# Issue order and buffering around the split-weight products: deferred weight preparation, pinned matmul order, double-buffered gate/up tiles and a split final store

A Trainium2 kernel in Tile, reviewed for correctness before it was run.

## The reference

~~~python
import math
import jax, jax.numpy as jnp
from jax import lax
import numpy as np
D_MODEL = 2048
BATCH = 1
SEQ = 512
DEPTH = 1
N_META = 16
ATTN_WIDTH = D_MODEL // 2
CONV_WIDTH = D_MODEL - ATTN_WIDTH
HEAD_DIM = 128
N_ATTN_HEADS = ATTN_WIDTH // HEAD_DIM
CONV_K = 3
D_FF = -(-(8 * D_MODEL) // (3 * 256)) * 256
Q_BLOCK = 128
IN_COLS = 3 * ATTN_WIDTH + 3 * CONV_WIDTH
EPS = 1e-6
kernel_name = "hymba_stickbreak_shortconv_swiglu"
def _rmsnorm(x, g):
    xf = x.astype(jnp.float32)
    y = xf * lax.rsqrt(jnp.mean(xf * xf, axis=-1, keepdims=True) + EPS)
    return (y * g.astype(jnp.float32)).astype(x.dtype)
def _stick_breaking_block(q_blk, k_ctx, v_ctx, q_start):
    nq = q_blk.shape[1]
    nk = k_ctx.shape[1]
    z = jnp.einsum('bqhd,bkhd->bhqk', q_blk.astype(jnp.float32),
                   k_ctx.astype(jnp.float32)) / math.sqrt(HEAD_DIM)
    qpos = q_start + jnp.arange(nq)
    kpos = jnp.arange(nk)
    causal = kpos[None, :] < qpos[:, None]
    log_beta = jax.nn.log_sigmoid(z)
    log_keep = jnp.where(causal, jax.nn.log_sigmoid(-z), 0.0)
    log_pass = lax.cumsum(log_keep, axis=3, reverse=True) - log_keep
    w = jnp.where(causal, jnp.exp(log_beta + log_pass), 0.0)
    o = jnp.einsum('bhqk,bkhd->bqhd', w, v_ctx.astype(jnp.float32))
    return o.astype(q_blk.dtype)
def _stick_breaking_attention(q, k, v):
    bounds = [(0, N_META)] + [(N_META + i * Q_BLOCK, N_META + (i + 1) * Q_BLOCK)
                              for i in range(SEQ // Q_BLOCK)]
    outs = [_stick_breaking_block(q[:, s:e], k[:, :e], v[:, :e], s) for s, e in bounds]
    return jnp.concatenate(outs, axis=1)
def _causal_dwconv(u, w):
    rhs = w[:, None, :].astype(u.dtype)
    return lax.conv_general_dilated(
        u, rhs, window_strides=(1,), padding=[(CONV_K - 1, 0)],
        dimension_numbers=('NWC', 'WIO', 'NWC'), feature_group_count=u.shape[-1])
def setup_inputs(seed: int = 0) -> dict:
    key = jax.random.key(seed)
    ks = jax.random.split(key, 16)
    f32 = jnp.float32
    def gain(k, shape):
        return 1.0 + 0.02 * jax.random.normal(k, shape, f32)
    return {
        "x": jax.random.normal(ks[0], (BATCH, SEQ, D_MODEL), f32),
        "meta_tokens": jax.random.normal(ks[1], (N_META, D_MODEL), f32),
        "g_mix": gain(ks[2], (DEPTH, D_MODEL)),
        "w_in": jax.random.normal(ks[3], (DEPTH, D_MODEL, IN_COLS), f32) * D_MODEL ** -0.5,
        "g_q": gain(ks[4], (DEPTH, HEAD_DIM)),
        "g_k": gain(ks[5], (DEPTH, HEAD_DIM)),
        "conv_w": jax.random.normal(ks[6], (DEPTH, CONV_K, CONV_WIDTH), f32) * CONV_K ** -0.5,
        "g_attn_out": gain(ks[7], (DEPTH, ATTN_WIDTH)),
        "g_conv_out": gain(ks[8], (DEPTH, CONV_WIDTH)),
        "w_out": jax.random.normal(ks[9], (DEPTH, D_MODEL, D_MODEL), f32) * D_MODEL ** -0.5,
        "g_ffn": gain(ks[10], (DEPTH, D_MODEL)),
        "w_gate": jax.random.normal(ks[11], (DEPTH, D_MODEL, D_FF), f32) * D_MODEL ** -0.5,
        "w_up": jax.random.normal(ks[12], (DEPTH, D_MODEL, D_FF), f32) * D_MODEL ** -0.5,
        "w_down": jax.random.normal(ks[13], (DEPTH, D_FF, D_MODEL), f32) * D_FF ** -0.5,
    }
def reference(x, meta_tokens, g_mix, w_in, g_q, g_k, conv_w, g_attn_out, g_conv_out,
              w_out, g_ffn, w_gate, w_up, w_down):
    b = x.shape[0]
    meta = jnp.broadcast_to(meta_tokens.astype(x.dtype)[None], (b, N_META, D_MODEL))
    h = jnp.concatenate([meta, x], axis=1)
    L = h.shape[1]
    for l in range(DEPTH):
        n = _rmsnorm(h, g_mix[l])
        p = n @ w_in[l]
        q, k, v, gb, gc, u = jnp.split(
            p, np.cumsum([ATTN_WIDTH, ATTN_WIDTH, ATTN_WIDTH, CONV_WIDTH, CONV_WIDTH]), axis=-1)
        q = _rmsnorm(q.reshape(b, L, N_ATTN_HEADS, HEAD_DIM), g_q[l])
        k = _rmsnorm(k.reshape(b, L, N_ATTN_HEADS, HEAD_DIM), g_k[l])
        v = v.reshape(b, L, N_ATTN_HEADS, HEAD_DIM)
        o_attn = _stick_breaking_attention(q, k, v).reshape(b, L, ATTN_WIDTH)
        o_conv = gb * _causal_dwconv(gc * u, conv_w[l])
        o = jnp.concatenate([_rmsnorm(o_attn, g_attn_out[l]),
                             _rmsnorm(o_conv, g_conv_out[l])], axis=-1)
        h = h + o @ w_out[l]
        n2 = _rmsnorm(h, g_ffn[l])
        h = h + (jax.nn.silu(n2 @ w_gate[l]) * (n2 @ w_up[l])) @ w_down[l]
    return h[:, N_META:]
_drawn_inputs = setup_inputs
def setup_inputs(seed=0):
    import zlib
    import numpy as np
    out = dict(_drawn_inputs(seed))
    spreads = {}
    factors = {'g_q': 8.0, 'g_k': 8.0, 'g_attn_out': 5.297, 'g_conv_out': 5.618, 'g_ffn': 5.113}
    for name, (base, spread) in spreads.items():
        noise = np.random.default_rng([zlib.crc32(name.encode()), seed]).standard_normal(out[name].shape)
        drawn = base * np.exp(spread * noise) if base else spread * noise
        out[name] = __import__('jax').numpy.asarray(drawn.astype(out[name].dtype))
    for name, factor in factors.items():
        out[name] = (out[name] * factor).astype(out[name].dtype)
    return out
~~~

## The kernel before

This version passed the check below.

Parts that the change does not touch are left out, as marked.

~~~python
import math
from contextlib import ExitStack
import concourse.bass as bass
import concourse.tile as tile
from concourse import mybir
from concourse.masks import make_identity
from concourse._compat import with_exitstack
F32 = mybir.dt.float32
F32R = mybir.dt.float32r
AF = mybir.ActivationFunctionType
ALU = mybir.AluOpType
PSUM = bass.MemoryType.PSUM
P = 128
D = 2048
SEQ = 512
META = 16
L = META + SEQ
HEADS = 8
FF = 5632
KT = D // P
FT = FF // P
CHUNKS = (4, 6, 6, 6)
T2 = SEQ // 2
EPS = 1e-6
Q0 = [0, 112, 240, 368, 496]
@with_exitstack
def hybrid_layer(ctx: ExitStack, tc: tile.TileContext, xT, w_in, w_out, w_gu, w_down, vecs, out):
    nc = tc.nc
    ve, sc, gp, pe = nc.vector, nc.scalar, nc.gpsimd, nc.tensor
    def open_pool(name, bufs=1, **kw):
        return tc.alloc_tile_pool(name=name, bufs=bufs, reuse_waits="tile", **kw)
    keep = ctx.enter_context(tc.tile_pool(name="keep", bufs=1))
# ... lines 33 to 41 left out
    def t512(cols=SEQ, tag="t", bufs=6):
        n_tmp[0] += 1
        return tmp.tile([P, cols], F32, tag=tag, bufs=bufs, name=f"tmp{n_tmp[0]}")
    def small(name):
        return sm.tile([P, 512], F32, tag="sm", name=name)
    vec = keep.tile([P, 75], F32, name="vec")
# ... lines 48 to 53 left out
    ones = const.tile([P, P], F32, name="ones")
    ve.memset(ones, 1.0)
    one = const.tile([P, 1], F32, name="one")
# ... lines 57 to 60 left out
    ident = const.tile([P, P], F32, name="ident")
    make_identity(nc, ident)
    later = const.tile([P, P], F32, name="later")
# ... lines 64 to 67 left out
    carry = const.tile([P, P], F32R, name="carry")
    ve.tensor_copy(carry, later)
    ve.tensor_copy(carry[0:1, :], ones[0:1, :])
    ones_r = keep.tile([P, P], F32R, name="ones_r")
    ve.tensor_copy(ones_r, ones)
    later_r = const.tile([P, P], F32R, name="later_r")
    ve.tensor_copy(later_r, later)
    gq_s = const.tile([P, 1], F32, name="gq_s")
    ve.tensor_scalar(gq_s, g_q, 1.0 / math.sqrt(P), None, ALU.mult)
    acc_h = hpool.tile([P, SEQ], F32, name="acc_h")
    hpool.tile([P, 24], F32, name="pad_h")
    sw_in = sw.tile([P, 6 * 8 * P], F32, name="sw_in")
    sw_split = sw.tile([P, 6 * 8 * P], F32R, name="sw_split")
    def w_place(t, n, i):
        return t[:, i * n * P : (i + 1) * n * P]
    FIRST = ((0, 2), (2, 4), (4, 8), (8, 12), (12, 16))
    CB = 2
    OUT_TILES = [k + 8 * half for k in range(8) for half in (1, 0)]
    groups_w = [
        [w_in[c, b] for c in (16, *(c + j for j in range(1, HEADS) for c in (8, 0, 16)), 32, 40, *range(24, 24 + CB)) for b in range(2)],
        [w_out[OUT_TILES[2 * i + t], b] for i in range(KT // 2) for t, b in (((0, 0), (1, 0), (0, 1), (1, 1)) if not i else ((0, 0), (0, 1), (1, 0), (1, 1)))],
    ]
    assert all(len(g) % 4 == 0 for g in groups_w)
    pairs = []
    for j in range(1, HEADS):
        pairs.append((8, [w_in[c + j, b] for b in range(2) for c in (32, 40)]))
        if j >= CB and j % 2:
            pairs.append((8, [w_in[c, b] for b in range(2) for c in (23 + j, 24 + j)]))
    CONV = len(pairs)
    def gate_up(f):
        return 8, [w_gu[n, f, k] for k in range(2) for n in range(2)]
    def two_down(j, n):
        return 2 * n, [
            w_down[4 * j + m : 4 * j + m + 3 : 2, k, :, : n * P].rearrange("t p c -> p t c") for k in range(2) for m in range(2)
        ]
    for f in range(FT):
        pairs.append(gate_up(f))
    k0 = CHUNKS[0]
    for j in range(KT // 4):
        pairs.append(two_down(j, k0))
    for n in CHUNKS[1:]:
        for j in range(KT // 2):
            pairs.append((n, [w_down[2 * j + m, k][:, k0 * P : (k0 + n) * P] for k in range(2) for m in range(2)]))
        k0 += n
    QUADS = ("11", "12", "22", "21")
    SIX = CONV + FT + KT // 4
    pieces = [("first", a, b) for a, b in FIRST for _ in range(2)]
    n_first = len(pieces)
    pieces += [("wide", 0, i) for i in range(len(groups_w[0]))]
    pieces += [("pair", i, s) for i in range(CONV) for s in range(7)]
    pieces += [("wide", 1, i) for i in range(len(groups_w[1]))]
    pieces += [("pair", i, s) for i in range(CONV, len(pairs)) for s in range(7)]
    quads, sums, split_w, used, wide, raws = {}, {}, [], [0], {}, []
    S_AHEAD = 2
    latest = [None]
    def load_first(i):
        _, a, b = pieces[i]
        at = w_place(sw_in, 8, 2 + (i + 1) % 2 * 2 + a // 8)
        raws.append(at[:, a % 8 * P : (a % 8 + b - a) * P])
        src = w_in[i % 2 * -8 + 8, a // 8][:, a % 8 * P : (a % 8 + b - a) * P]
        tc.keep_in_program_order(nc.sync.dma_start(raws[i], src))
    def quad_place(i, q):
        m = QUADS.index(q)
        return w_place(sw_in, pairs[i][0], m if i < SIX else (4 * (i - SIX) + m) % 6)
    def load_quad(i, q):
        if i < len(pairs):
            n, srcs = pairs[i]
            quads[i, q] = quad_place(i, q)
            src, dst = srcs[("11", "12", "21", "22").index(q)], quads[i, q]
            if len(src.shape) == 3:
                dst = dst.rearrange("p (t c) -> p t c", t=2)
            nc.sync.dma_start(dst, src)
    def load_wide(g, i):
        if i < len(groups_w[g]):
            wide[g, i] = w_place(sw_in, 8, i % 4)
            return nc.sync.dma_start(wide[g, i], groups_w[g][i])
        load_quad((0, CONV)[g], QUADS[i % 4])
    def load_next(i, q):
        m = QUADS.index(q)
        if i == CONV - 1:
            load_wide(1, m)
        elif i < SIX:
            load_quad(i + 1, q)
            if i + 1 == SIX and m == 3:
                load_quad(SIX + 1, QUADS[0])
        else:
            load_quad(i + 1 + (m + 2) // 4, QUADS[(m + 2) % 4])
    def split_quad(src, n, half=None):
        if half is None:
            at = (len(split_w) + 1) % (S_AHEAD + 1) * 16 * P
            hi, lo = (sw_split[:, at + i * n * P : at + (i + 1) * n * P] for i in range(2))
        else:
            at = half * 8 * P
            hi, lo = (sw_split[:, at + i * 4 * P : at + (i * 4 + n) * P] for i in range(2))
        sc.copy(hi, src)
        latest[0] = ve.tensor_tensor(lo, src, hi.bitcast(F32), ALU.subtract)
        split_w.append((hi, lo))
    def add_quads(i, name, a, b):
        n = pairs[i][0]
        sums[name] = w_place(sw_in, n, (4 if n == 8 else 6) + ((name == "t3") ^ i % 2))
        return ve.tensor_tensor(sums[name], a, b, ALU.add)
    def add_t3(i, b):
        t3 = add_quads(i, "t3", b["12"], b["22"])
        if i == CONV + 1:
            tc.keep_in_program_order(t3)
        load_next(i, "12")
    def add_last(i, b):
        ve.tensor_tensor(sums["t2"], sums["t2"], b["21"], ALU.add)
        load_next(i, "21")
    FIRST_ORDER = (5, 0, 1, 2, 3, 4, 6)
    def prepare():
        kind, i, s = pieces[len(split_w)]
        with tc.high_priority():
            if kind == "first":
                at = len(split_w)
                split_quad(raws[at], s - i, at % 6)
                if at + 1 == n_first:
                    for i in (2, 3):
                        tc.keep_in_program_order(load_wide(0, i))
                return
            if kind == "wide":
                split_quad(wide[i, s], 8)
                load_wide(i, s + 4)
                return
            n, swapped = pairs[i][0], i in (0, CONV)
            if swapped:
                s = FIRST_ORDER[s]
            b = {q: quads[i, q] for q in ("11", "12", "21", "22") if (i, q) in quads}
            if s == 0:
                split_quad(b["11"], n)
                t1 = add_quads(i, "t1", b["11"], b["12"])
                if i == CONV + 1:
                    tc.keep_in_program_order(t1)
                load_next(i, "11")
            elif s == 1:
                split_quad(sums["t1"], n)
                sums["t2"] = sums["t1"]
                latest[0] = ve.tensor_tensor(sums["t2"], sums["t2"], b["22"], ALU.add)
                if not swapped:
                    add_t3(i, b)
            elif s == 2:
                split_quad(sums["t2"], n)
                if swapped:
                    with tc.issue_after(latest[0].ins):
                        add_t3(i, b)
            elif s == 3:
                split_quad(b["22"], n)
                load_next(i, "22")
            elif s == 4:
                split_quad(sums["t3"], n)
            elif s == 5:
                split_quad(b["21"], n)
                if not swapped:
                    add_last(i, b)
            else:
                if swapped:
                    with tc.issue_after(latest[0].ins):
                        add_last(i, b)
                split_quad(sums["t2"], n)
                if i + 1 == SIX:
                    load_quad(SIX + 1, QUADS[1])
    def next_w():
        ahead = max(min(n_first, used[0] + 6), used[0] + 1 + S_AHEAD)
        if used[0] < n_first:
            ahead = min(ahead, n_first + 1)
        while len(split_w) < min(len(pieces), ahead):
            if n_first < len(split_w) <= n_first + S_AHEAD:
                with tc.issue_after(read_q0[3].ins):
                    prepare()
            else:
                prepare()
        used[0] += 1
        return split_w[used[0] - 1]
    waiting = []
    def after(k_tiles, work):
        waiting.append([k_tiles, work])
    def tick():
        for w in waiting:
            w[0] -= 1
        while any(w[0] <= 0 for w in waiting):
            w = next(w for w in waiting if w[0] <= 0)
            waiting.remove(w)
            w[1]()
    def product_steps(parts, acts, n):
        k, last = 0, n - 1
        while k <= last:
            hi, lo = next_w()
            ws = [(hi[:, a : a + P], lo[:, a : a + P]) for a in range(0, hi.shape[-1], P)]
            for n_part, (ps, a, b) in enumerate(parts):
                for i, (wh, wl) in enumerate(ws):
                    ah, al = acts[k + i]
                    pe.matmul(ps, wh, ah[:, a:b], start=k + i == 0, stop=False)
                    pe.matmul(ps, wh, al[:, a:b], start=False, stop=False)
                    pe.matmul(ps, wl, ah[:, a:b], start=False, stop=k + i == last)
                    if (n_part * len(ws) + i + 1) % len(parts) == 0:
                        tick()
            k += len(ws)
            yield
    def product(parts, acts):
        for _ in product_steps(parts, acts, len(acts)):
            pass
    def split(hi, lo, src, eng=ve):
        return sc.copy(hi, src), eng.tensor_tensor(lo, src, hi.bitcast(F32), ALU.subtract)
    def rsqrt(dst, v, n, y=None, t=None, eng=ve, times=None):
        y = t512(n, "r", 3) if y is None else y
        t = t512(n, "r", 3) if t is None else t
        sc.activation(y[:, :n], v, AF.Ln)
        sc.activation(y[:, :n], y[:, :n], AF.Exp, scale=-0.5)
        last = sc.activation(t[:, :n], y[:, :n], AF.Square)
        if times is not None:
            eng.tensor_tensor(y[:, :n], y[:, :n], times, ALU.mult)
        eng.scalar_tensor_tensor(t[:, :n], t[:, :n], -0.5, v, ALU.mult, ALU.mult)
        eng.scalar_tensor_tensor(dst, t[:, :n], 1.5, y[:, :n], ALU.add, ALU.mult)
        return last
    def square_sum(acc, src, first, s=None, eng=gp):
        if first:
            sc.activation(acc, src, AF.Square)
        else:
            s = t512(src.shape[-1], "r", 3)[:, : src.shape[-1]] if s is None else s
            sc.activation(s, src, AF.Square)
            eng.tensor_tensor(acc, acc, s, ALU.add)
    dram = ctx.enter_context(tc.tile_pool(name="dram", bufs=1, space=bass.MemoryType.DRAM))
    accp = open_pool("accp")
    xpool = open_pool("xpool", KT, side="right")
    H = L // 2
    n_tiles = [npool.tile([P, 2, L + 48], F32R, name=f"n{k}")[:, :, 40:] for k in range(KT)]
    n_parts = [[t[:, part] for part in range(2)] for t in n_tiles]
    npool.tile([P, 52], F32, name="pad_n")
    n_hl = []
    accs = [rpool.tile([P, L], F32, name=f"acc_x{i}") for i in range(2)]
    acc = accs[0]
    ms, r, eps_r2, r2 = accs[1], rpool.tile([P, L], F32, name="r"), accs[1], acc
# ... lines 300 to 309 left out
    def load_x(k):
        xts.append(xpool.tile([P, L], F32, tag="xt", name=f"xt{k}"))
# ... lines 312 to 327 left out
    def parts_of_all(ps):
        return [(ps[:, 0, T2:], 0, T2), (ps[:, 1, : L - T2], T2, L)]
    def two(t):
        return t.rearrange("p (a b) -> p a b", a=2)
    def read_qk(ps, g, cols):
# ... lines 333 to 337 left out
    pk0 = pp.tile([P, 2, 512], F32, tag="pp", name="pk0")
    pq0 = pp.tile([P, 2, 512], F32, tag="pp", name="pq0")
# ... lines 340 to 367 left out
    kns = [apool.tile([P, 640], F32, name=f"kn{i}") for i in range(1)]
    for t in kns:
        gp.memset(t[:, L:640], 0.0)
    for tag, n in (("kh", 384), ("kl", 384), ("sh", L), ("sl", L), ("qn", SEQ), ("qh", SEQ), ("ql", SEQ), ("bh", 288), ("bl", 288), ("sp", 1344)):
        apool.tile([P, n], F32 if tag in ("qn", "sp") else F32R, tag=tag, name=f"first_{tag}")
    accp.tile([P, 48], F32, name="pad_acc")
    acc_c = accp.tile([P, SEQ], F32, name="acc_c")
    acc_a = accp.tile([P, SEQ], F32, name="acc_a")
    stpool = open_pool("stpool")
    N = T2 + 2
    C0 = META - 2
    mix_dram = dram.tile([P, 4, 8, 2 * N], F32R, name="mix_dram")
    MIX_AT = (1, 2, 0, 3)
    xpool2 = open_pool("xpool2")
    oa_dram = [dram.tile([P, 2, SEQ], F32R, name=f"oa_dram{h}") for h in range(HEADS)]
    def stage(name):
        return stpool.tile([P, 4 * N], F32R, tag="st_o", bufs=2, name=name)
    xs = {}
    def load_mix(k):
        xs[k] = xpool2.tile([P, 4, N], F32, tag="x", name=f"x_mix{k}")
# ... lines 388 to 403 left out
    def qk_norm(read, dst, parts_of, name):
        raw, s, cols = read[:3]
        sh = apool.tile([P, L], F32R, tag="sh", name=f"sh_{name}")[:, :cols]
        sl = apool.tile([P, L], F32R, tag="sl", name=f"sl_{name}")[:, :cols]
# ... lines 408 to 422 left out
    SEG = [(0, 512), (512, 912), (912, 1344)]
    def head(h):
        if h:
            pk = pp.tile([P, 2, 512], F32, tag="pp", name=f"pk{h}")
# ... lines 427 to 429 left out
        kh = apool.tile([P, 384], F32R, tag="kh", name=f"kh{h}")
        kl = apool.tile([P, 384], F32R, tag="kl", name=f"kl{h}")
        after(8 if h else 19, qk_norm(read, kn[:, :L], (kh, kl, 384), f"k{h}"))
        if h:
            load_mix(h - 1)
            pq = pp.tile([P, 2, 512], F32, tag="pp", name=f"pq{h}")
            product([(pq[:, 0, :], META, L)], n_hl)
        read = read_qk(pq[:, 0, :], gq_s, SEQ) if h else read_q0
        qn = apool.tile([P, SEQ], F32, tag="qn", name=f"qn{h}")
        qh = apool.tile([P, SEQ], F32R, tag="qh", name=f"qh{h}")
        ql = apool.tile([P, SEQ], F32R, tag="ql", name=f"ql{h}")
        after(9 if h else 22, qk_norm(read, qn, (qh, ql, SEQ), f"q{h}"))
        pv = pp.tile([P, 2, 512], F32, tag="pp", name=f"pv{h}")
# ... lines 443 to 447 left out
    def attend(h, kn, kh, kl, qn, qh, ql, vt):
# ... lines 449 to 452 left out
        vh = apool.tile([P, 384], F32R, tag="vh", name=f"vh{h}")
        vl = apool.tile([P, 384], F32R, tag="vl", name=f"vl{h}")
        v32 = apool.tile([P, 256], F32, tag="v32", name=f"v32{h}")
# ... lines 456 to 469 left out
        lw = apool.tile([P, 1344], F32, tag="lw", name=f"lw{h}")
        sp = apool.tile([P, 1344], F32, tag="sp", name=f"sp{h}")
        lb = apool.tile([P, 1344], F32, tag="lb", name=f"lb{h}")
# ... lines 473 to 481 left out
        for s in (2, 1, 0):
# ... lines 483 to 490 left out
            th = apool.tile([P, b - a], F32R, tag=f"th{s}", name=f"sph{h}_{s}")
            tl = apool.tile([P, b - a], F32R, tag=f"tl{s}", name=f"spl{h}_{s}")
            split(th, tl, sp[:, a:b])
            hl[s] = (th, tl)
            if s == 2:
# ... lines 496 to 500 left out
                bh = apool.tile([P, 288], F32R, tag="bh", name=f"bh{h}")
                bl = apool.tile([P, 288], F32R, tag="bl", name=f"bl{h}")
# ... lines 503 to 505 left out
        def sums(s):
# ... lines 507 to 523 left out
            ve.tensor_tensor(lb[:, a:b], lb[:, a:b], c[:, : b - a], ALU.subtract)
            sc.activation(lw[:, a:b], lb[:, a:b], AF.Exp)
            causal(lw, s)
            n = (512, 400, 272)[s]
            th = apool.tile([P, b - a], F32R, tag=f"th{s}", name=f"wh{h}_{s}")
            tl = apool.tile([P, b - a], F32R, tag=f"tl{s}", name=f"wl{h}_{s}")
            split(th[:, :n], tl[:, :n], lw[:, a : a + n])
            ws[s] = (th[:, :n], tl[:, :n])
            if s == 0:
                after(11, lambda: mix(ws))
        def mix(ws):
            o = small(f"o{h}")
            for b in range(3):
                kk, q0 = slice(b * P, (b + 1) * P), Q0[b]
                th, tl = ws[b]
                pe.matmul(o[:, q0:], vh[:, kk], th, start=b == 0, stop=False)
                pe.matmul(o[:, q0:], vh[:, kk], tl, start=False, stop=False)
                pe.matmul(o[:, q0:], vl[:, kk], th, start=False, stop=False)
            pe.matmul(o[:, Q0[3] :], v32[:, :P], lw[:, 1184:1328], start=False, stop=False)
            pe.matmul(o[:, Q0[4] :], v32[:16, P:], lw[:16, 1328:1344], start=False, stop=True)
            g = g_att[:, h : h + 1]
            st = stage(f"st_o{h}")[:, : 2 * SEQ].rearrange("p (a b) -> p a b", a=2)
            hi = sc.activation(st[:, 0], o, AF.Copy, scale=g)
            lo = ve.scalar_tensor_tensor(st[:, 1], o, g, st[:, 0].bitcast(F32), ALU.mult, ALU.subtract)
            square_sum(acc_a, o, h == 0, eng=ve)
            gp.dma_start(oa_dram[h], st)
            if h < HEADS - 1:
                with tc.issue_after(hi.ins), tc.issue_after(lo.ins):
                    mix_x(h)
        after(14, lambda: sums(2))
    for h in range(HEADS):
        head(h)
    def token_scale(acc, dst, count, name, work, eng=ve, in_order=False):
        sh, sl, v, y, t = work
        split(sh, sl, acc, eng)
        ps = small(f"ss_{name}")
        first_sum = pe.matmul(ps, ones_r, sh, start=True, stop=False)
        if in_order:
            tc.keep_in_program_order(first_sum)
        pe.matmul(ps, ones_r, sl, start=False, stop=True)
        ve.tensor_scalar(v, ps, 1.0 / count, EPS, ALU.mult, ALU.add)
        return rsqrt(dst, v, SEQ, y, t, eng)
    def cu_product(name):
        ps = pp.tile([P, 2, 512], F32, tag="pp", name=name)
        product([(ps[:, t, :N], C0 + t * T2, C0 + t * T2 + N) for t in range(2)], n_hl)
        return ps
    def conv3(y, cu, j):
        sc.activation(y, cu[:, :SEQ], AF.Copy, scale=cw[:, 3 * j : 3 * j + 1])
        for t in (1, 2):
            ve.scalar_tensor_tensor(y, cu[:, t : t + SEQ], cw[:, 3 * j + t : 3 * j + t + 1], y, ALU.mult, ALU.add)
    def gated(p, j, y, gb, s):
        ve.tensor_tensor(p, y, gb, ALU.mult)
        square_sum(acc_c, p, j == 0, s, ve)
        sc.activation(p, p, AF.Copy, scale=g_cnv[:, j : j + 1])
    load_mix(7)
    after(19, lambda: mix_x(7))
# ... lines 580 to 588 left out
    pb = pp.tile([P, 2, 512], F32, tag="pp", name="pb0")
    product([(pb[:, 0, :], META, L)], n_hl)
    gb0 = t512(L, "v", 2)[:, :SEQ]
    ve.tensor_tensor(gb0, pb[:, 0, :], r[:, META:], ALU.mult)
    assert not waiting
    apool.release()
    xpool2.release()
    stpool.release()
    ocpool = open_pool("ocpool")
    def oc_slot(i, dt, name):
        return ocpool.tile([P, SEQ], dt, tag=f"oc{i}", name=name)
    OC_ORDER = (0, 1, 2, 3, 4, 5, 7, 6)
    ocf = {0: oc_slot(0, F32, "p0")}
    gated(ocf[0], 0, y0, gb0, t512(L, "r", 3)[:, :SEQ])
    tmp.release()
    const.release()
    mixp = open_pool("mixp")
    mixed = [[mixp.tile([P, 4, 2, N], F32R, name=f"mixed{i}_{m}") for m in range(2)] for i in (1, 2, 3)]
    for i, t in enumerate(mixed):
        for m in range(2):
            with tc.high_priority(1 << 20):
                gp.dma_start(t[m].rearrange("p k a n -> p k (a n)"), mix_dram[:, MIX_AT[i], 4 * m : 4 * m + 4])
    ctmp = open_pool("ctmp", side="right")
    def raw_block(kh, th, a=0, n=N):
        at = C0 + th * T2 + a
        return lambda part, k: n_parts[k + 8 * kh][part][:, at : at + n]
    def mixed_block(t, a=0, n=N):
        return lambda part, k: t[k // 4][:, k % 4, part, a : a + n]
    def last_block(a=0, n=N):
        return lambda part, k: n_parts[k][part][:, C0 + N + a : C0 + N + a + n]
    def conv_acts(a=0, n=N):
# ... lines 620 to 626 left out
    CN = SEQ + 2
    gb1 = oc_slot(7, F32, "gb1")
    pb = pp.tile([P, 2, 512], F32, tag="pp", name="pb1")
# ... lines 630 to 635 left out
    for k in range(8):
        tc.keep_in_program_order(gp.dma_start(n_tiles[k][:, :, C0 + N : C0 + 2 * N], mix_dram[:, MIX_AT[3], k].rearrange("p (a n) -> p a n", a=2)))
    sides_c = ctmp.tile([P, 3, N], F32, name="sides_c")
    def wide_product(parts, acts):
        hi, lo = next_w()
        for ps, a, b in parts:
            for n, (k, ah, al) in enumerate(acts):
                kk = slice(k * P, (k + 1) * P)
                pe.matmul(ps, hi[:, kk], ah[:, a:b], start=n == 0, stop=False)
                pe.matmul(ps, hi[:, kk], al[:, a:b], start=False, stop=False)
                pe.matmul(ps, lo[:, kk], ah[:, a:b], start=False, stop=n == 7)
                if b == SEQ:
                    tick()
    def block_product(ps, act, start):
        hi, lo = next_w()
        i = pieces[used[0] - 1][1]
        m = max(1, ps.shape[-1] // T2)
        cols = ps.shape[-1] // m
        n = pairs[i][0] // m
        for j in range(m):
            p, skip = ps[:, j * cols : (j + 1) * cols], m > 1 or not start
            for k in range(n):
                kk = slice((j * n + k) * P, (j * n + k + 1) * P)
                ah, al = act(0, k), act(1, k)
                pe.matmul(p, hi[:, kk], ah, start=start and j == k == 0, stop=False, skip_group_check=skip)
                pe.matmul(p, hi[:, kk], al, start=False, stop=False, skip_group_check=skip)
                pe.matmul(p, lo[:, kk], ah, start=False, stop=k == n - 1, skip_group_check=skip)
    between = []
    def go_between():
        if between:
            with tc.high_priority(), tc.issue_after(latest[0].ins):
                between.pop(0)()
    def pair_product(acts, cols, out2, side, fifth=None):
        i = pieces[used[0]][1]
        def bank(name):
            return xyz.tile([P, 512], F32, tag=name, name=f"{name}{i}")[:, :cols]
        def read_out(dst, src):
            with tc.high_priority(1 << 20 if i in (CONV, CONV + 1) else 0):
                sc.copy(dst, src)
        y, z, x = bank("y"), bank("z"), bank("x")
        p1, p5, u2 = side
        first = i in (0, CONV)
        if first:
            block_product(y, acts[5], True)
            go_between()
        block_product(x, acts[0], True)
        read_out(p1, x)
        go_between()
        block_product(z, acts[1], True)
        go_between()
        read_out(p5, z)
        block_product(x, acts[2], False)
        read_out(u2, x)
        block_product(z, acts[3], False)
        ve.scalar_tensor_tensor(out2[0], z, -1.0, u2, ALU.mult, ALU.subtract)
        block_product(x, acts[4], False)
        ve.scalar_tensor_tensor(out2[1], x, -1.0, p5, ALU.mult, ALU.subtract)
        if fifth:
            fifth()
        if not first:
            block_product(y, acts[5], True)
        return y, lambda: (block_product(x, acts[6], False), x)[1]
    def conv_pair(j):
        u = ctmp.tile([P, CN], F32, tag="cu", bufs=2, name=f"cu{j}")
        y, last = pair_product(conv_acts(), N, [u[:, t * T2 : t * T2 + N] for t in range(2)], [sides_c[:, t] for t in range(3)])
        ve.tensor_tensor(u, u, r2[:, C0:], ALU.mult)
        c = sides_c[:, 0, :T2]
        ve.tensor_tensor(c, y[:, :T2], c, ALU.add)
        ve.tensor_tensor(u[:, :T2], u[:, :T2], c, ALU.mult)
        x = last()
        ve.tensor_tensor(u[:, T2:], x, u[:, T2:], ALU.mult)
        ocf[j] = ctmp.tile([P, SEQ], F32, tag="work0", name="y6") if j == 6 else oc_slot(min(j, 6), F32, f"y{j}")
        conv3(ocf[j], u, j)
    def gate_pair(j):
        b1 = ctmp.tile([P, CN], F32, tag="cu", bufs=2, name=f"b{j}")[:, :SEQ]
        b0 = ctmp.tile([P, CN], F32, name=f"b{j - 1}", tag="b0")[:, :SEQ]
        y, last = pair_product(conv_acts(2, T2), T2, [b1[:, t * T2 : (t + 1) * T2] for t in range(2)], [sides_c[:, t, :T2] for t in range(3)])
        ve.tensor_tensor(b1, b1, r[:, META:], ALU.mult)
        gated(ocf[j], j, ocf[j], b1, b1)
        c = sides_c[:, 0, :T2]
        ve.tensor_tensor(c, y, c, ALU.add)
        ve.tensor_tensor(b0[:, :T2], c, r[:, META : META + T2], ALU.mult)
        x = last()
        ve.tensor_tensor(b0[:, T2:], x, r[:, META + T2 :], ALU.mult)
        gated(ocf[j - 1], j - 1, ocf[j - 1], b0, b0)
    def scale_a():
        w = [ctmp.tile([P, SEQ], F32, tag=f"work{i}", name=f"work_a{i}") for i in range(3)]
        token_scale(acc_a, acc_a, 1024, "a", (oc_slot(6, F32R, "acc_hi"), oc_slot(7, F32R, "acc_lo"), *w))
    for j in range(1, HEADS):
        conv_pair(j)
# ... lines 726 to 733 left out
    oa_all = [oapool.tile([P, 4, 2, SEQ], F32R, name=f"oa{i}") for i in range(2)]
    for h in range(HEADS):
        gp.dma_start(oa_all[h // 4][:, h % 4], oa_dram[h])
    oc_hi = oapool.tile([P, HEADS, SEQ], F32R, name="oc_hi")
# ... lines 738 to 748 left out
    def slots(pool, dt, m, n, name, **kw):
        c = 2 * m * n * T2
        t = pool.tile([P, c + 64], dt, name=name, **kw)
# ... lines 752 to 755 left out
    def pad(pool, n):
        pool.tile([P, n // 4], F32, name=f"pad_{pool.name}")
# ... lines 758 to 761 left out
    fx = {i: dram.tile([P, 2, 8, T2], F32R, name=f"fx{i}") for i in (4, 6)}
    def wide_tmp(tag, dt=F32, bufs=1):
        n_tmp[0] += 1
        return hbuf.tile([P, SEQ], dt, tag=tag, bufs=bufs, name=f"w{n_tmp[0]}")
# ... lines 766 to 773 left out
    def out_tile():
        i = len(ps_out)
        ps_out.append([[(xyz.tile([P, 512], F32, tag=t, name=f"po{i}{t}"), 0, SEQ)] for t in ("x", "z")])
        if i == KT - 1:
            z, y = ps_out[i][1][0][0], xyz.tile([P, 512], F32, tag="y", name=f"po{i}y")
# ... lines 779 to 785 left out
    for i, j in enumerate(OUT_TILES):
# ... lines 787 to 792 left out
        if i == KT - 2:
# ... lines 794 to 797 left out
            sides = fp.tile([P, 3 * T2], F32, name="sides")
# ... lines 799 to 817 left out
        if half == 1:
            src = hbuf.tile([P, 6, T2], F32, tag="src", name=f"src{k}")
        def residual(eng):
            ve.tensor_tensor(t1, ps[0][0][0], acc_a, ALU.mult)
            eng.tensor_tensor(hj, hj, t1, ALU.add)
# ... lines 823 to 849 left out
        if i == KT - 1:
            with tc.high_priority(1 << 20):
                residual(ve)
                split_f(0, 0)
            between.extend([third_block, fourth_block, fifth_block])
        else:
            residual(gp if half else ve)
            if half:
                split_f(5, 2)
            else:
# ... lines 860 to 862 left out
                fourth_block()
            st = two(wide_tmp("st", F32R, 2))
            split(st[:, 0], st[:, 1], src[:, 3 if half else 1])
            gp.dma_start(fx[6 if half else 4][:, :, k], st)
            if i == KT - 2:
                with tc.high_priority(1 << 20):
                    load_f(6, 8)
        if i < KT - 1:
            square_sum(acc_h, hj, i == 0, t1)
        (gp if i < KT - 1 else nc.sync).dma_start(out[j], hj)
    assert not waiting
    acts = [acts[s] for s in range(7)]
    def ffn_pair(acts, c1, c2, fifth=None):
        cols = c1.shape[-1]
        side = [sides[:, n * T2 : n * T2 + cols] if cols == T2 or not n else c2[:, 2 - n] for n in range(3)]
        views = [lambda part, k, t=t: t[:, part, k] for t in acts]
        y, last = pair_product(views, cols, [c2[:, t] for t in range(2)], side, fifth)
        ve.tensor_tensor(c1[:, 0], y, side[0], ALU.add)
        return last()
    gu_pool = open_pool("gu_pool")
    def h_scale():
        w = apool.tile([P, 5, SEQ], F32R, tag="s5", name="work_r")
        a, b = apool.tile([P, 2, SEQ], F32, tag="odd", name="work_a"), apool.tile([P, SEQ], F32, tag="even", name="work_b")
        with tc.high_priority(1 << 20):
            last = token_scale(acc_h, acc_h, D, "h", (w[:, 0], w[:, 1], a[:, 0], a[:, 1], b), ve, True)
            with tc.issue_after(last.ins):
                sc.preload_act_table_set("silu_and_others")
    r_h = two(acc_h)
    fd = [[dram.tile([P, 2, n, T2], F32R, name=f"fd{c}_{s}") for s in range(7)] for c, n in enumerate(CHUNKS)]
    at = [(c, k) for c, n in enumerate(CHUNKS) for k in range(n)]
    def store_acts(blks, n, slots, kp):
        t = apool.tile([P, 2, n, T2], F32R, tag=f"s{n}", name=f"s{kp}_{n}")
        split(t[:, 0], t[:, 1], blks)
        c, k = at[kp]
        for i, s in enumerate(slots):
            if kp < FT // 2 - 1:
                gp.dma_start(fd[c][s][:, :, k], t[:, :, i])
            else:
                nc.sync.dma_start(fd[c][s][:, :, k].bitcast(F32), t[:, :, i].bitcast(F32))
    even = [None]
    def gate(f, g1, u1, x):
        if f < 2 * CHUNKS[0]:
            ve.tensor_tensor(u1, u1, r_h, ALU.mult)
        sc.copy(g1[:, 1], x)
        ve.tensor_tensor(g1, g1, r_h, ALU.mult)
        sc.activation(g1, g1, AF.Silu)
        if f % 2 == 0:
            even[0] = even_f = apool.tile([P, 3, T2], F32, tag="even", name=f"even{f}")
            ve.tensor_tensor(even_f[:, 0:3:2], g1, u1, ALU.mult)
            ve.tensor_tensor(even_f[:, 1], even_f[:, 0], even_f[:, 2], ALU.subtract)
            store_acts(even_f[:, 0:2], 2, (0, 4), f // 2)
        else:
            even_f = even[0]
            odd = apool.tile([P, 5, T2], F32, tag="odd", name=f"odd{f}")
            ve.tensor_tensor(odd[:, 0:2], g1, u1, ALU.mult)
            ve.tensor_tensor(odd[:, 2], odd[:, 1], even_f[:, 2], ALU.subtract)
            ve.scalar_tensor_tensor(odd[:, 3], odd[:, 2], -1.0, even_f[:, 0], ALU.mult, ALU.subtract)
            ve.scalar_tensor_tensor(odd[:, 4], odd[:, 3], -1.0, odd[:, 0], ALU.mult, ALU.subtract)
            store_acts(odd, 5, (5, 6, 1, 2, 3), f // 2)
    def load_acts(c, s):
# ... lines 923 to 932 left out
    for f in range(FT):
        g1 = gu_pool.tile([P, 2, T2], F32, tag="c1", name=f"g{f}")
        u1 = gu_pool.tile([P, 2, T2], F32, tag="c2", name=f"u{f}")
# ... lines 936 to 941 left out
    first = open_pool("ring_first", side="right")
    with tc.high_priority(1 << 20):
        for s in range(1, 7):
            load_acts(0, s)
    d_first = first.tile([P, 4, SEQ], F32, name="d_first")
    pad(first, 11936 - 8192)
    gate(FT - 1, g1, u1, x)
    apool.release()
    gu_pool.release()
    fpool_last.release()
    cpool = open_pool("cpool")
    d = cpool.tile([P, 4, SEQ], F32, name="d")
# ... lines 954 to 956 left out
    def add_down(j, c):
        gp.dma_start(two(out[j]), c, accum_op=ALU.add)
    def part(c, n):
        return c[:, :, n * T2 : (n + 1) * T2]
    def down(c1, c2, acts, j, so_far):
        x = ffn_pair(acts, c1, c2)
        ve.tensor_tensor(c2, c2, r_h, ALU.mult)
        if so_far:
            ve.tensor_tensor(c2, c2, so_far[1], ALU.add)
            nc.sync.dma_start(two(out[2 * j + 1]), c2)
        else:
            add_down(2 * j + 1, c2)
        for k, src in enumerate((c1[:, 0], x)):
            ve.tensor_tensor(c1[:, k], src, r_h[:, k], ALU.mult)
            if so_far:
                ve.tensor_tensor(c1[:, k], c1[:, k], so_far[0][:, k], ALU.add)
        if so_far:
            nc.sync.dma_start(two(out[2 * j]), c1)
        else:
            add_down(2 * j, c1)
    for j in range(KT // 4):
        for s in range(2 * j - 2, 2 * j) if j else ():
            load_acts(1, s)
        c1, c2 = ((d, d_first)[j % 2][:, m : m + 2] for m in (0, 2))
        x = ffn_pair([rings[0, s] for s in range(7)], c1, c2)
        if j == KT // 4 - 1:
            first.release()
            rings_p[1] = open_pool("ring_a", side="right")
# ... lines 985 to 987 left out
            load_acts(1, 6)
        sc.copy(c1[:, 1], x)
        for m, c in ((1, c2), (0, c1)):
            for n in range(2):
                add_down(4 * j + 2 * n + m, part(c, n))
    for c in range(1, len(CHUNKS)):
        for j in range(KT // 2):
            if 1 <= j <= 5:
                load_acts(c + 1, j - 1)
            c1, c2 = (two(d[:, j % 2 * 2 + m]) for m in range(2))
            so_far = None
            if c == len(CHUNKS) - 1 and j == KT // 2 - 1:
                hh = slots(rings_p[1], F32, 1, 6, "hh", tag="ring4")[0]
                so_far = [hh[:, :, n] for n in range(2)]
                for n in range(2):
                    gp.dma_start(so_far[n], two(out[2 * j + n]))
            down(c1, c2, [rings[c, s] for s in range(7)], j, so_far)
            if j == KT // 2 - 1:
                for s in (5, 6):
# ... lines 1007 to 1017 left out
def kernel(**inputs):
# ... lines 1019 to 1054 left out
    args = [nc.dram_tensor(n, v.shape, mybir.dt.from_np(v.dtype), kind="ExternalInput").ap() for n, v in arrays.items()]
    out = nc.dram_tensor("out_T", (KT, P, SEQ), F32, kind="ExternalOutput").ap()
# ... lines 1057 to 1062 left out
~~~

## The change

The revision tightens the instruction order at phase boundaries, so that the vector engine frees PSUM banks before it prepares weights for the next pair. The low half of the first weight block of the pairs after pair 0 and pair `CONV` is put off until the `out2[1]` read-out. For the `two_down` pairs, the same preparation is issued after that read-out. Opening matmuls and most `mixed` loads are held in program order, and the first products take the low weights before the low activations. Gate/up result tiles get two buffers, and the last output tile is stored in two halves so that its first half leaves earlier.

~~~diff
--- before.py
+++ after.py
@@ -1,6 +1,6 @@
 import math
-from contextlib import ExitStack
+from contextlib import ExitStack, nullcontext
 import concourse.bass as bass
 import concourse.tile as tile
 from concourse import mybir
 from concourse.masks import make_identity
@@ -118,9 +118,10 @@
     pieces += [("wide", 1, i) for i in range(len(groups_w[1]))]
     pieces += [("pair", i, s) for i in range(CONV, len(pairs)) for s in range(7)]
     quads, sums, split_w, used, wide, raws = {}, {}, [], [0], {}, []
     S_AHEAD = 2
-    latest = [None]
+    READ_FIRST = range(CONV + FT, SIX)
+    latest, opened, put_off = [None], [None], []
     def load_first(i):
         _, a, b = pieces[i]
         at = w_place(sw_in, 8, 2 + (i + 1) % 2 * 2 + a // 8)
         raws.append(at[:, a % 8 * P : (a % 8 + b - a) * P])
@@ -151,18 +152,22 @@
             if i + 1 == SIX and m == 3:
                 load_quad(SIX + 1, QUADS[0])
         else:
             load_quad(i + 1 + (m + 2) // 4, QUADS[(m + 2) % 4])
-    def split_quad(src, n, half=None):
+    def split_quad(src, n, half=None, later=False):
         if half is None:
             at = (len(split_w) + 1) % (S_AHEAD + 1) * 16 * P
             hi, lo = (sw_split[:, at + i * n * P : at + (i + 1) * n * P] for i in range(2))
         else:
             at = half * 8 * P
             hi, lo = (sw_split[:, at + i * 4 * P : at + (i * 4 + n) * P] for i in range(2))
         sc.copy(hi, src)
-        latest[0] = ve.tensor_tensor(lo, src, hi.bitcast(F32), ALU.subtract)
+        def low():
+            latest[0] = ve.tensor_tensor(lo, src, hi.bitcast(F32), ALU.subtract)
+        if not later:
+            low()
         split_w.append((hi, lo))
+        return low
     def add_quads(i, name, a, b):
         n = pairs[i][0]
         sums[name] = w_place(sw_in, n, (4 if n == 8 else 6) + ((name == "t3") ^ i % 2))
         return ve.tensor_tensor(sums[name], a, b, ALU.add)
@@ -193,12 +198,22 @@
             if swapped:
                 s = FIRST_ORDER[s]
             b = {q: quads[i, q] for q in ("11", "12", "21", "22") if (i, q) in quads}
             if s == 0:
-                split_quad(b["11"], n)
-                t1 = add_quads(i, "t1", b["11"], b["12"])
-                if i == CONV + 1:
-                    tc.keep_in_program_order(t1)
+                if i - 1 in (0, CONV):
+                    low = split_quad(b["11"], n, later=True)
+                    def rest():
+                        low()
+                        if i - 1 == CONV:
+                            add_quads(i, "t1", b["11"], b["12"])
+                        load_next(i, "11")
+                    put_off.append(rest)
+                    if i - 1 != CONV:
+                        add_quads(i, "t1", b["11"], b["12"])
+                    return
+                with tc.issue_after(opened[0].ins) if i - 1 in READ_FIRST else nullcontext():
+                    split_quad(b["11"], n)
+                    add_quads(i, "t1", b["11"], b["12"])
                 load_next(i, "11")
             elif s == 1:
                 split_quad(sums["t1"], n)
                 sums["t2"] = sums["t1"]
@@ -256,10 +271,10 @@
             for n_part, (ps, a, b) in enumerate(parts):
                 for i, (wh, wl) in enumerate(ws):
                     ah, al = acts[k + i]
                     pe.matmul(ps, wh, ah[:, a:b], start=k + i == 0, stop=False)
-                    pe.matmul(ps, wh, al[:, a:b], start=False, stop=False)
-                    pe.matmul(ps, wl, ah[:, a:b], start=False, stop=k + i == last)
+                    for w, x in ((wl, ah), (wh, al)) if used[0] <= n_first else ((wh, al), (wl, ah)):
+                        pe.matmul(ps, w, x[:, a:b], start=False, stop=k + i == last and x is (al if used[0] <= n_first else ah))
                     if (n_part * len(ws) + i + 1) % len(parts) == 0:
                         tick()
             k += len(ws)
             yield
@@ -554,14 +569,15 @@
     for h in range(HEADS):
         head(h)
     def token_scale(acc, dst, count, name, work, eng=ve, in_order=False):
         sh, sl, v, y, t = work
-        split(sh, sl, acc, eng)
-        ps = small(f"ss_{name}")
-        first_sum = pe.matmul(ps, ones_r, sh, start=True, stop=False)
-        if in_order:
-            tc.keep_in_program_order(first_sum)
-        pe.matmul(ps, ones_r, sl, start=False, stop=True)
+        with tc.high_priority(1 << 20 if in_order else 0):
+            split(sh, sl, acc, eng)
+            ps = small(f"ss_{name}")
+            first_sum = pe.matmul(ps, ones_r, sh, start=True, stop=False)
+            if in_order:
+                tc.keep_in_program_order(first_sum)
+            pe.matmul(ps, ones_r, sl, start=False, stop=True)
         ve.tensor_scalar(v, ps, 1.0 / count, EPS, ALU.mult, ALU.add)
         return rsqrt(dst, v, SEQ, y, t, eng)
     def cu_product(name):
         ps = pp.tile([P, 2, 512], F32, tag="pp", name=name)
@@ -606,9 +622,11 @@
     mixed = [[mixp.tile([P, 4, 2, N], F32R, name=f"mixed{i}_{m}") for m in range(2)] for i in (1, 2, 3)]
     for i, t in enumerate(mixed):
         for m in range(2):
             with tc.high_priority(1 << 20):
-                gp.dma_start(t[m].rearrange("p k a n -> p k (a n)"), mix_dram[:, MIX_AT[i], 4 * m : 4 * m + 4])
+                load = gp.dma_start(t[m].rearrange("p k a n -> p k (a n)"), mix_dram[:, MIX_AT[i], 4 * m : 4 * m + 4])
+                if i or m:
+                    tc.keep_in_program_order(load)
     ctmp = open_pool("ctmp", side="right")
     def raw_block(kh, th, a=0, n=N):
         at = C0 + th * T2 + a
         return lambda part, k: n_parts[k + 8 * kh][part][:, at : at + n]
@@ -656,9 +674,11 @@
             p, skip = ps[:, j * cols : (j + 1) * cols], m > 1 or not start
             for k in range(n):
                 kk = slice((j * n + k) * P, (j * n + k + 1) * P)
                 ah, al = act(0, k), act(1, k)
-                pe.matmul(p, hi[:, kk], ah, start=start and j == k == 0, stop=False, skip_group_check=skip)
+                opening = pe.matmul(p, hi[:, kk], ah, start=start and j == k == 0, stop=False, skip_group_check=skip)
+                if j == k == 0:
+                    tc.keep_in_program_order(opening)
                 pe.matmul(p, hi[:, kk], al, start=False, stop=False, skip_group_check=skip)
                 pe.matmul(p, lo[:, kk], ah, start=False, stop=k == n - 1, skip_group_check=skip)
     between = []
     def go_between():
@@ -688,9 +708,12 @@
         read_out(u2, x)
         block_product(z, acts[3], False)
         ve.scalar_tensor_tensor(out2[0], z, -1.0, u2, ALU.mult, ALU.subtract)
         block_product(x, acts[4], False)
-        ve.scalar_tensor_tensor(out2[1], x, -1.0, p5, ALU.mult, ALU.subtract)
+        opened[0] = ve.scalar_tensor_tensor(out2[1], x, -1.0, p5, ALU.mult, ALU.subtract)
+        while put_off:
+            with tc.high_priority(), tc.issue_after(opened[0].ins):
+                put_off.pop()()
         if fifth:
             fifth()
         if not first:
             block_product(y, acts[5], True)
@@ -878,16 +901,15 @@
         views = [lambda part, k, t=t: t[:, part, k] for t in acts]
         y, last = pair_product(views, cols, [c2[:, t] for t in range(2)], side, fifth)
         ve.tensor_tensor(c1[:, 0], y, side[0], ALU.add)
         return last()
-    gu_pool = open_pool("gu_pool")
+    gu_pool = open_pool("gu_pool", 2)
     def h_scale():
         w = apool.tile([P, 5, SEQ], F32R, tag="s5", name="work_r")
         a, b = apool.tile([P, 2, SEQ], F32, tag="odd", name="work_a"), apool.tile([P, SEQ], F32, tag="even", name="work_b")
-        with tc.high_priority(1 << 20):
-            last = token_scale(acc_h, acc_h, D, "h", (w[:, 0], w[:, 1], a[:, 0], a[:, 1], b), ve, True)
-            with tc.issue_after(last.ins):
-                sc.preload_act_table_set("silu_and_others")
+        last = token_scale(acc_h, acc_h, D, "h", (w[:, 0], w[:, 1], a[:, 0], a[:, 1], b), ve, True)
+        with tc.issue_after(last.ins):
+            sc.preload_act_table_set("silu_and_others")
     r_h = two(acc_h)
     fd = [[dram.tile([P, 2, n, T2], F32R, name=f"fd{c}_{s}") for s in range(7)] for c, n in enumerate(CHUNKS)]
     at = [(c, k) for c, n in enumerate(CHUNKS) for k in range(n)]
     def store_acts(blks, n, slots, kp):
@@ -969,11 +991,10 @@
         for k, src in enumerate((c1[:, 0], x)):
             ve.tensor_tensor(c1[:, k], src, r_h[:, k], ALU.mult)
             if so_far:
                 ve.tensor_tensor(c1[:, k], c1[:, k], so_far[0][:, k], ALU.add)
-        if so_far:
-            nc.sync.dma_start(two(out[2 * j]), c1)
-        else:
+                nc.sync.dma_start(two(out[2 * j])[:, k], c1[:, k])
+        if not so_far:
             add_down(2 * j, c1)
     for j in range(KT // 4):
         for s in range(2 * j - 2, 2 * j) if j else ():
             load_acts(1, s)
~~~

## The check

The check is the build for the chip, then a run in the instruction-level simulator with its race detector on. The run must end, and the outputs must be finite and agree with the reference within bounds. The ways it can end:

A. it passes
B. a data race: two accesses to the same memory (SBUF, PSUM or DRAM) that nothing orders, a PSUM bank conflict among them
C. a semaphore race: a wait that different increments can meet, or an increment or clear that is not ordered with a wait and can change what the wait sees
D. deadlock or hang: instructions wait on each other for ever, whether the build finds the cycle, the simulator stops, or the run times out
E. NaN or inf turns up in an output or on the way
F. wrong values: finite, but they differ from the reference by more than the check allows
G. a read of memory that was never written or still holds another tile's data, or an access out of bounds
H. the build refuses the kernel: no space, an operand or instruction that the hardware rules do not allow, or a check of the builder such as low-precision accumulation
I. the chip stops the program with an error

## The review, before the run

**Deferred preparation (`put_off`).** `next_w` prepares up to `used[0] + 1 + S_AHEAD`, so piece p's call prepares piece p+2. Pair 0 and pair `CONV` run y, x, z, x, z, x, then `last()`. The next pair's s=0 is piece base+7, prepared at base+5, which is `block_product(x, acts[4], False)`. The `while put_off` loop comes right after that call, before `last()` prepares base+8. So `low()` and `sums["t1"]` exist before s=1 needs them, and `lo` is written before its matmul is traced.

- **`sw_split` slot.** Base+7 uses (base+8)%3, last used by base+4, whose matmuls are already traced. Safe.
- **`sums` slot.** Pair 1 (or 11) puts t1 in slot 5, which held the previous pair's t3. That t3 was split at s=4, prepared three calls into the pair. Safe.
- **Reload of "11".** `load_next(i, "11")` is deferred together with `low()`. For pair 1 the t1 add is traced earlier; for pair 11 it sits inside `rest`. Both readers are traced before the overwriting DMA.
- **Closures.** `i`, `b` and `low` belong to one `prepare` call. The parameter `later` shadows the constant tile only inside `split_quad`.

**Ordering edges.** For `READ_FIRST`, s=0 of pair i is prepared at pair i-1's y product, after `opened[0]` was set in that same pair. The edge points to an earlier instruction. The edges from `put_off` also point backward. Pinning `opening` fixes a PE order that the trace already satisfies. No tile is written in one slot and then needed again after its successor, so no cycle shows. The exact meaning of `keep_in_program_order` is the remaining unknown; it is already used on matmuls and DMAs, and inside `high_priority`.

**Matmul reorder.** With `used[0] <= n_first` the order is hi·hi, lo·hi, hi·lo, and stop falls on `x is al`. Otherwise stop falls on `x is ah`. Each group opens once and stops on its last matmul. `used[0]` is already incremented, so the comparison selects exactly the first pieces. Only the rounding order changes.

**`token_scale`.** Only priorities move. `ps` is read after both matmuls through data dependences. The table preload still follows `last`, the Square after Ln and Exp.

**Final store.** `two(out[2 * j])[:, k]` and `c1[:, k]` are both [128, 256]. Each half is stored after its own add, which needs `so_far[0]`, loaded from `out` after the earlier accumulations. The two halves are disjoint. Ordered.

**`mixed` loads.** The pin changes only the issue order on the gpsimd queue; `mix_dram` and pool dependences are unchanged.

**SBUF space (least trusted).** `open_pool("gu_pool", 2)` takes the two 2 KiB tags from 4096 to 8192 bytes. The Trainium skill's SBUF page gives about 208 KiB usable, 212992 bytes. Among the visible or inferred residents in gate/up are:

- `sw_in` and `sw_split`: 49152
- `hpool`: 2144
- seven activation blocks of 16640: 116480
- `sides`: 3072
- the activation pool's tags (4096 + 10240 + 5120 + 3072): 22528

That is 193376. With 8192 and roughly 1.5 KB of constants and padding, these come to about 203 KB. These fit by themselves; whether other pools, such as the `hbuf` pool, still used by `between` during the first pair, are open with them, hidden lines decide. In `ring_first`, `d_first` and its pad add 11936 at the end; the smaller down-projection rings probably replace most activation blocks by then, but those lines are hidden too. The second buffer itself is harmless: `g1` and `u1` are fully written each trip.

**Uninitialised reads and numerics.** No new partial writes appear. PSUM start flags are unchanged in `block_product`.

Chances: A 0.66, B 0.03, C 0.01, D 0.08, E 0.01, F 0.03, G 0.02, H 0.15, I 0.01.

Forecast: A.

## The result

The version passed the check. It also gave the right result on a Trainium2 chip.

## Which parts matter

Each of these was run through the same check:

- the change without its part at lines 197 to 261 (from `split_quad(b["11"], n)`) of the kernel before: passed the check
- the change without its part at lines 558 to 610 (from `split(sh, sl, acc, eng)`) of the kernel before: passed the check

## Why

The full change passed, and both shorter runs passed too. Leaving out lines 197 to 261 drops the put-off preparation, the `READ_FIRST` edge and the new matmul order. Leaving out lines 558 to 610 drops the priority block in `token_scale` and the pinned `mixed` loads. So the pass does not hang on either group taken alone; no run leaves out both and keeps the rest. The following says why they do no harm.

**Put-off preparation.** `ahead` comes to `used[0] + 1 + S_AHEAD`, so the call that hands out piece u prepares piece u+2. In pair 0 and pair `CONV` the y product runs first, so `block_product(x, acts[4], False)` takes piece base+5 and prepares base+7, the next pair's s=0. The loop `while put_off:` follows the `opened[0]` read-out in the same call. Of that pair's products, only `last()` comes later: it takes base+6 and prepares base+8, which splits `sums["t1"]`. So `lo` and, for pair `CONV + 1`, t1 are traced before any reader, and Tile's tracking supplies the waits.

A drain placed after `last()` would have let base+8 find the old `sums["t1"]` entry of pair `CONV` and split the wrong weights, which are finite (not run).

**The raw "11" quad.** `load_next(i, "11")` reloads the place that `b["11"]` names. In `rest` it comes after `low()`, and after the t1 add where that add is put off. For pair 1 the add is traced before. Moving the load in front of `low()` would make `low()` depend on the next pair's data (not run).

**No circle.** `low()` is tied behind `opened[0]`, which needs the matmuls of pieces up to base+5. Those splits were traced before base+7's. The split slot (base+8)%3 was last used by base+4, whose matmuls come earlier in the code. For `READ_FIRST`, base+4 is the `acts[4]` block, `opened[0]` follows it, and the y product then prepares base+7, so the edge points back inside the same pair. A stale `opened[0]` would only weaken the ordering.

**Matmul order.** `next_w` has already raised `used[0]`, so `used[0] <= n_first` selects exactly the ten first pieces. `stop` falls on `al` there and on `ah` elsewhere, in both cases the third matmul of the triple. `start` stays on the hi·hi matmul. The sum changes only in rounding order.

**Final store.** Each `nc.sync.dma_start(two(out[2 * j])[:, k], c1[:, k])` follows the add into the same half. That add reads `so_far[0]`, which was loaded from `out`, so the earlier load is complete. The halves do not overlap, and `if not so_far:` keeps the accumulating path apart. Without that guard the last tile would have been added a second time (not run).

**Space.** `open_pool("gu_pool", 2)` raises two 2048-byte tags from 4096 to 8192 bytes per partition. The build accepted it, so it fits.

**What stays open.** Apart from the version before, which lacks the whole change, no run leaves out the second `gu_pool` buffer, the pinned `opening` matmuls or the split store, so what is known of them rests on the full pass, the chip run and reading. The exact rule of `keep_in_program_order` is not shown. The precise SBUF margin depends on lines that are left out.

## On a chip

The accumulating stores into `out` are a place to watch: the Trainium skill's page "DMA: Bandwidth & Descriptors" says that another write landing between an accumulate's read and its write is lost, so such stores need a wait on the earlier DMA's semaphore. The check looks for unordered DRAM accesses too, and it passed. The chip run gave the right result, but nothing shown covers repeated runs or whether the new order is faster.

## The review in hindsight

The forecast was right. The deciding step was the count "so piece p's call prepares piece p+2", carried through to "The `while put_off` loop comes right after that call, before `last()` prepares base+8." It settles the one place where a Python closure could have left a stale dictionary entry or an unwritten `lo`. The slot check with (base+8)%3 and the order of the "11" reload close two further ways to read wrong weights.

One step was thin. "No tile is written in one slot and then needed again after its successor, so no cycle shows" states the absence of a deadlock after saying that the edges point backward, but without walking the chain. The code allows the walk: `low()` waits for `opened[0]`, `opened[0]` waits for matmuls up to base+5, and their splits are traced before base+7. With that chain written down, the share of the 0.08 for D that stood for the put-off edges could have been lower; the unknown rule of `keep_in_program_order` would have stayed.

The space sum reached about 203 KB against 208 KiB and named the hidden pools as what would decide it. The sum left out `accp`, and it was the build that showed the fit.

## What to carry to other kernels

When work is put off into closures, count which call prepares which piece, and check that the drain comes before the first call that looks up what the closure writes. Keep a buffer's reload behind every put-off read of it. For each added ordering edge, follow what its target waits for and confirm that the chain only runs back in code order. When a pool's `bufs` grows, add up bytes per partition over all pools that are open together at any point while it is open.
